# A change to a kernel

A Trainium2 kernel in Tile. Each change is traced through the code before it is run; then its result is given, and at the end why.

## The inputs

From the reference program:

~~~python
D_MODEL = 1024
BATCH = 1
SEQ = 1024
DEPTH = 1
N_HEADS = 8
N_KV_HEADS = 2
HEAD_DIM = 64
Q_WIDTH = N_HEADS * HEAD_DIM
KV_WIDTH = N_KV_HEADS * HEAD_DIM
ROPE_THETA = 500000.0
ROT_FRACTION = 4
IDX_HEADS = 8
IDX_DIM = 64
IDXQ_WIDTH = IDX_HEADS * IDX_DIM
TOPK_MAX = 256
Q_BLOCK = 128
CONV_DIM = 512
CONV_WIDTH = 3
N_BRANCHES = 2
IN_SPLIT_SIZES = (Q_WIDTH, KV_WIDTH, KV_WIDTH, IDXQ_WIDTH, IDX_DIM, IDX_HEADS,
                  CONV_DIM, CONV_DIM, CONV_DIM, N_BRANCHES * D_MODEL)
IN_WIDTH = Q_WIDTH + 2 * KV_WIDTH + IDXQ_WIDTH + IDX_DIM + IDX_HEADS + 3 * CONV_DIM + N_BRANCHES * D_MODEL
N_GROUPS = 4
EXPERTS_PER_GROUP = 8
N_EXPERTS = N_GROUPS * EXPERTS_PER_GROUP
EXPERT_TOPK = 2
D_EXPERT = 512
EXPERT_BLOCK = 128
LN_EPS = 1e-5
DEEPNORM_ALPHA = (2 * DEPTH) ** 0.25
DEEPNORM_BETA = (8 * DEPTH) ** -0.25
kernel_name = "hybrid_dsa_shortconv_hmoe_block"
_drawn_inputs = setup_inputs
def setup_inputs(seed: int = 0) -> dict:
    key = jax.random.key(seed)
    ks = jax.random.split(key, 20)
    nrm = jax.random.normal
    L = DEPTH
    v_lo = Q_WIDTH + KV_WIDTH
    v_hi = v_lo + KV_WIDTH
    w_in = nrm(ks[1], (L, D_MODEL, IN_WIDTH), jnp.float32) * D_MODEL ** -0.5
    w_in = w_in.at[:, :, v_lo:v_hi].multiply(DEEPNORM_BETA)
    return {
        "x": nrm(ks[0], (BATCH, SEQ, D_MODEL), jnp.float32),
        "w_in": w_in,
        "gate_bias": 0.01 * nrm(ks[2], (L, N_BRANCHES * D_MODEL), jnp.float32),
        "w_attn_up": nrm(ks[3], (L, Q_WIDTH, D_MODEL), jnp.float32) * Q_WIDTH ** -0.5 * DEEPNORM_BETA,
        "w_conv_up": nrm(ks[4], (L, CONV_DIM, D_MODEL), jnp.float32) * CONV_DIM ** -0.5 * DEEPNORM_BETA,
        "conv_w": nrm(ks[5], (L, CONV_WIDTH, CONV_DIM), jnp.float32) * CONV_WIDTH ** -0.5,
        "w_out": nrm(ks[6], (L, D_MODEL, D_MODEL), jnp.float32) * D_MODEL ** -0.5 * DEEPNORM_BETA,
        "ln1_g": 1.0 + 0.02 * nrm(ks[7], (L, D_MODEL), jnp.float32),
        "ln1_b": 0.02 * nrm(ks[8], (L, D_MODEL), jnp.float32),
        "router_group_w": nrm(ks[9], (L, D_MODEL, N_GROUPS), jnp.float32) * D_MODEL ** -0.5,
        "router_group_b": 0.01 * nrm(ks[10], (L, N_GROUPS), jnp.float32),
        "router_expert_w": nrm(ks[11], (L, N_GROUPS, D_MODEL, EXPERTS_PER_GROUP), jnp.float32) * D_MODEL ** -0.5,
        "router_expert_b": 0.01 * nrm(ks[12], (L, N_GROUPS, EXPERTS_PER_GROUP), jnp.float32),
        "w_gate_e": nrm(ks[13], (L, N_EXPERTS, D_MODEL, D_EXPERT), jnp.float32) * D_MODEL ** -0.5,
        "w_up_e": nrm(ks[14], (L, N_EXPERTS, D_MODEL, D_EXPERT), jnp.float32) * D_MODEL ** -0.5,
        "w_down_e": nrm(ks[15], (L, N_EXPERTS, D_EXPERT, D_MODEL), jnp.float32) * D_EXPERT ** -0.5 * DEEPNORM_BETA,
        "ln2_g": 1.0 + 0.02 * nrm(ks[16], (L, D_MODEL), jnp.float32),
        "ln2_b": 0.02 * nrm(ks[17], (L, D_MODEL), jnp.float32),
    }
def setup_inputs(seed=0):
    import zlib
    import numpy as np
    out = dict(_drawn_inputs(seed))
    spreads = {}
    factors = {'gate_bias': 41.528,
     'w_attn_up': 3.267,
     'router_group_b': 8.0,
     'router_expert_b': 21.19,
     'ln2_g': 8.152,
     'ln2_b': 8.206}
    for name, (base, spread) in spreads.items():
        noise = np.random.default_rng([zlib.crc32(name.encode()), seed]).standard_normal(out[name].shape)
        drawn = base * np.exp(spread * noise) if base else spread * noise
        out[name] = __import__('jax').numpy.asarray(drawn.astype(out[name].dtype))
    for name, factor in factors.items():
        out[name] = (out[name] * factor).astype(out[name].dtype)
    return out
~~~

## The kernel

This version passes the check below. Parts that the changes do not touch are left out, as marked.

~~~python
import math
from contextlib import ExitStack, contextmanager
import numpy as np
import concourse.bass as bass
import concourse.tile as tile
from concourse import mybir
F32 = mybir.dt.float32
F32R = mybir.dt.float32r
I16 = mybir.dt.int16
U16 = mybir.dt.uint16
I32 = mybir.dt.int32
AF = mybir.ActivationFunctionType
OP = mybir.AluOpType
AX = mybir.AxisListType
P = 128
S = 1024
D = 1024
KT = D // P
NB = S // P
NH = 8
HD = 64
NE = 32
DE = 512
TOPK = 256
LN_EPS = 1e-5
ALPHA = 2.0 ** 0.25
NEG = -1.0e30
NOVF = 15
QUOTA = {"w": 5, "c": 8, "a": 3, "g": 3}
LATE = 20000
AHEAD = 2
BATCH = 6
SPARE = (5, 6, 11)
SPAGES = 8
PREFETCH = 6
FINE = 10
ORDER = (2, 3, 6, 7, 0, 1, 4, 5)
EARLY_OUT = 5
OUT_STEP = 2
SIG = 2
ATH = 1
ROWS_AT = (0, 4)
HOLD = 50
NSQ = 2
OHB = 8
SQT = "g"
E1 = 1
MEMS = 1
G0 = 2
LO0 = 2
ATAG = "c"
OUT_AT = 3
NT = 3
LAST = 4
DVE_NORM = ()
POOL_NORM = ()
FAST = ()
FINISH = {}
LAG = 3
EARLY_FIN = False
ACT_SUB = True
YTAG = {29: "aa", 30: "ac", 31: "cw"}
MINFILL = 400.
MINFILL0 = 500.
FILLEND = 32
ET = mybir.EngineType
def build(tc, I, out):
    nc = tc.nc
    es = ExitStack()
    PSUM = bass.MemoryType.PSUM
    const = es.enter_context(tc.tile_pool(name="const", bufs=1))
    dram = es.enter_context(tc.tile_pool(name="dram", bufs=1, space=bass.MemoryType.DRAM))
    ot_d = dram.tile([P, 4, S], F32, name="ot_d")
    qn_d = dram.tile([S, 512], F32, name="qn_d")
    ga_d = dram.tile([8, P, S], F32, name="ga_d")
    gc_d = dram.tile([8, P, S], F32, name="gc_d")
    h1_d = dram.tile([S, D], F32, name="h1_d")
    y_d = dram.tile([S, D], F32, name="y_d")
    def iota(shape, pattern, base, mult, name, pool=None):
        t = (pool or const).tile(shape, F32, name=name)
        nc.gpsimd.iota(t, pattern=pattern, base=base, channel_multiplier=mult,
                       allow_small_or_imprecise_dtypes=True)
        return t
    bias01 = const.tile([P, 2 * P], F32, name="bias01")
    diff = bias01[:, P:]
    nc.gpsimd.iota(diff, pattern=[[1, P]], base=0, channel_multiplier=-1, allow_small_or_imprecise_dtypes=True)
    identr = const.tile([P, P], F32R, name="identr")
# ... lines 88 to 91 left out
    wis = const.tile([P, NB, 8], F32, name="wis")
    big = es.enter_context(tc.tile_pool(name="big", bufs=16))
    pg = es.enter_context(tc.tile_pool(name="pg", bufs=1))
    def page(name, shape=(P, 1024), dt=F32, tag="w"):
        return pg.tile(list(shape), dt, name=name, tag=tag, bufs=QUOTA[tag])
    def prio(offset):
        @contextmanager
        def g():
            tc.cur_priority += offset
            yield
            tc.cur_priority -= offset
        return g()
    def slot(name, shape=(P, 1024), dt=F32R):
        return big.tile(list(shape), dt, name=name, tag="er")
    def part(name, shape, tag, bufs, dt=F32, pool=None):
        return (pool or kv).tile(list(shape), dt, name=name, tag=tag, bufs=bufs)
    exps = {}
    def split(src, hi, lo, hi_eng="act", lo_eng="dve"):
        if hi_eng == "act":
            exps["last"] = nc.scalar.activation(hi, src, AF.Copy).ins
        else:
            nc.vector.tensor_copy(hi, src)
        eng = nc.vector if lo_eng == "dve" else nc.gpsimd
        i = eng.tensor_tensor(lo, src, hi.bitcast(F32), op=OP.subtract)
        if lo_eng == "dve":
            exps["lo"] = i.ins
    def load_split(src, r, h, l, lo_eng="dve"):
        nc.sync.dma_start(r, src)
        split(r, h, l, lo_eng=lo_eng)
    def mm3(ps, sh, sl, mh, ml, start, stop):
        nc.tensor.matmul(ps, sh, mh, start=start, stop=False)
        nc.tensor.matmul(ps, sh, ml, start=False, stop=False)
        return nc.tensor.matmul(ps, sl, mh, start=False, stop=stop).ins
    dp = ExitStack()
    ps = dp.enter_context(tc.tile_pool(name="ps", bufs=2, space=PSUM))
    def psf(name, shape=(P, 512), tag="f", dt=F32):
        return ps.tile(list(shape), dt, name=name, tag=tag, bufs={"f": 2, "l": 3, "tr": 2, "pv": 1}[tag])
    d0 = ExitStack()
    kv = d0.enter_context(tc.tile_pool(name="kv", bufs=1))
    def load_pair(name, i, cols, tag, w, rtag="w"):
        r = page("wr", [P, 2, cols], tag=rtag)
        h = page("wh", [P, 2, cols], F32R, tag)
        l = page("wl", [P, 2, cols], F32R, tag)
        load_split(I[name][:, 2 * i:2 * i + 2], r, h, l)
        w[0].extend((h[:, 0], h[:, 1]))
        w[1].extend((l[:, 0], l[:, 1]))
# ... lines 138 to 148 left out
    cosb = const.tile([P, NB, 16], F32, name="cosb")
    nc.sync.dma_start(cosb, I["rope"][0])
    sinb = const.tile([P, NB, 16], F32, name="sinb")
    nc.sync.dma_start(sinb, I["rope"][1])
    gbias = const.tile([P, 16], F32, name="gbias")
    nc.sync.dma_start(gbias, I["gate_bias"])
    cw = const.tile([P, 4, 3], F32, name="cw")
    nc.sync.dma_start(cw, I["conv_w"])
    kT = kv.tile([P, 4, S], F32R, name="kT")
    kiT = [page("kiT", dt=F32R, tag="g") for _ in range(2)]
    vhl = kv.tile([P, NB, 2, P], F32R, name="vhl")
    def load_nat(name, cols, tags):
        w = [], []
        for i in range(4):
            load_pair(name, i, cols, tags[i], w, "wg"[i % 2])
        return w
    def proj_nat(w, cols, t):
        p = psf("pj")
        for k in range(KT):
            mm3(p[:, :cols], xh[k][:, t * P:(t + 1) * P], xl[k][:, t * P:(t + 1) * P], w[0][k], w[1][k],
                k == 0, k == KT - 1)
        return p
    def rope(n, t, heads):
        c = cosb[:, t, :][:, None, :].to_broadcast([P, heads, 16])
        s0 = sinb[:, t, 0:8][:, None, :].to_broadcast([P, heads, 8])
        s1 = sinb[:, t, 8:16][:, None, :].to_broadcast([P, heads, 8])
        a = kv.tile([P, 8, 16], F32, name="ropea", tag="ropea", bufs=1)
        b = kv.tile([P, 8, 16], F32, name="ropeb", tag="ropeb", bufs=1)
        a, b = a[:, :heads], b[:, :heads]
        nc.gpsimd.tensor_tensor(b[:, :, 0:8], n[:, :, 8:16], s0, op=OP.mult)
        nc.gpsimd.tensor_tensor(b[:, :, 8:16], n[:, :, 0:8], s1, op=OP.mult)
        nc.gpsimd.tensor_tensor(a, n[:, :, 0:16], c, op=OP.mult)
        nc.gpsimd.tensor_tensor(n[:, :, 0:16], a, b, op=OP.add)
    def stack(n, flip=0):
        st = page("st", [P, NH, 2, HD], F32R, "a")
        n3 = n.rearrange("p (h d) -> p h d", h=NH)
        for a, h0, h1 in ((0, 0, NH - flip), (1, NH - flip, NH)):
            if h1 > h0:
                nc.vector.tensor_copy(st[:, h0:h1, a], n3[:, h0:h1])
                nc.gpsimd.tensor_tensor(st[:, h0:h1, 1 - a], n3[:, h0:h1], st[:, h0:h1, a].bitcast(F32),
                                        op=OP.subtract)
        return st
    def stack_T(st, qT, half):
        tr = psf("tr", (P, 4, P), "tr", F32R)
        for h in range(4):
            nc.tensor.transpose(tr[:, h], st[:, 4 * half + h].rearrange("p a d -> p (a d)"), identr)
        nc.scalar.activation(qT[:, 4 * half:4 * half + 4], tr, AF.Copy)
# ... lines 196 to 222 left out
    for t in range(2, NB):
# ... lines 224 to 229 left out
        for half in range(2):
            stack_T(st, qT, half)
        L = (t + 1) * P
        sc = kv.tile([P, L], F32, name=f"score{t}")
# ... lines 234 to 256 left out
    keys = kv.tile([P, 18 * P], U16, name="keys")
    def topk(blocks):
        ng = len(blocks)
        V = nc.vector
        def tmp(name, dt=F32):
            return const.tile([P, ng], dt, name=f"{name}{blocks[0]}")
        cnt, acc, neg, sg, off, need = [tmp(n) for n in ("cnt", "acc", "neg", "sg", "off", "need")]
        hi, lo, msk = [tmp(n, I32) for n in ("thi", "tlo", "msk")]
        L = [(t + 1) * P for t in blocks]
        key = [keys[:, sum(L[:i]):sum(L[:i + 1])] for i in range(ng)]
        def count(op, dt, c, o):
            for i in range(ng):
                V.tensor_scalar(junk[:, :L[i]], key[i].bitcast(dt), c[:, i:i + 1], None, op0=op, op1=OP.add,
                                accum_out=o[:, i:i + 1])
        def descend(name, base, dt, above=None):
            c = tmp(name)
            V.memset(c, base + 32768.0)
            for bit in range(15, -1, -1):
                count(OP.is_ge, dt, c, cnt)
                if above is not None:
                    V.tensor_tensor(cnt, cnt, above, op=OP.add)
                step = float(1 << bit)
                V.tensor_scalar(acc, cnt, TOPK - 0.5, step, op0=OP.is_ge, op1=OP.mult)
                V.scalar_tensor_tensor(c, acc, -step / 2 if bit else -1.0, c, op0=OP.add, op1=OP.add)
            return c
# ... lines 282 to 287 left out
        above = tmp("above")
        count(OP.is_gt, I16, th, above)
        V.tensor_scalar(neg, th, 0.0, None, op0=OP.is_lt)
        V.tensor_scalar(sg, neg, -2.0, 1.0, op0=OP.mult, op1=OP.add)
        V.tensor_scalar(off, neg, 65535.0, None, op0=OP.mult)
# ... lines 293 to 299 left out
        V.tensor_scalar(msk, neg, 32767.0, None, op0=OP.mult)
        V.tensor_tensor(hi, hi, msk, op=OP.bitwise_xor)
        V.tensor_scalar(hi, hi, 16, None, op0=OP.logical_shift_left)
        V.tensor_tensor(tl, tl, sg, op=OP.mult)
        V.tensor_tensor(lo, tl, off, op=OP.add)
        V.tensor_tensor(hi, hi, lo, op=OP.bitwise_or)
        for i, t in enumerate(blocks):
            s = score[t]
            T = hi.bitcast(F32)[:, i:i + 1]
# ... lines 309 to 316 left out
    def load_col(j, rtag="a"):
        r = page("cr", [P, KT, P], tag=rtag)
        h = page("ch", [P, KT, P], F32R)
        l = page("cl", [P, KT, P], F32R)
        load_split(I["w_ct"][j], r, h, l, "pool")
        return h, l
    def proj_col(j, use):
        h, l = load_col(j)
        for n in range(2):
            c = slice(n * 512, n * 512 + 512)
            p = psf("pc")
            for k in range(KT):
                mm3(p, h[:, k], l[:, k], xh[k][:, c], xl[k][:, c], k == 0, k == KT - 1)
            use(p, c)
    def load_up(name, j, late=False):
        w = page("uw", [P, 2, 4, P], F32R)
        r = page("ur", [P, 4, P], tag="a") if late else part("ur", [P, 4, P], "u", 2)
        load_split(I[name][j], r, w[:, 0], w[:, 1], "pool")
        return w
    convh, convl = [], []
    conv_y = {}
    def conv_in(i):
        cc = page("cc", tag="g")
        proj_col(3 * i, lambda p, c: nc.scalar.activation(cc[:, c], p, AF.Copy))
        proj_col(3 * i + 1, lambda p, c: nc.vector.tensor_tensor(cc[:, c], p, cc[:, c], op=OP.mult))
        y = page("y", tag="g")
        nc.vector.tensor_scalar(y, cc, cw[:, i, 2:3], None, op0=OP.mult)
        nc.vector.scalar_tensor_tensor(y[:, 1:], cc[:, :S - 1], cw[:, i, 1:2], y[:, 1:], op0=OP.mult, op1=OP.add)
        nc.vector.scalar_tensor_tensor(y[:, 2:], cc[:, :S - 2], cw[:, i, 0:1], y[:, 2:], op0=OP.mult, op1=OP.add)
        conv_y[i] = y
    def conv_out(i):
        y = conv_y[i]
        h = page("convh", dt=F32R, tag="c")
        l = page("convl", dt=F32R, tag="c")
        def gated(p, c):
            nc.vector.tensor_tensor(y[:, c], p, y[:, c], op=OP.mult)
            split(y[:, c], h[:, c], l[:, c], lo_eng="pool")
        proj_col(3 * i + 2, gated)
        convh.append(h)
        convl.append(l)
    def up_half(uw, xh, xl, n, p):
        for k in range(4):
            yield mm3(p, uw[:, 0, k], uw[:, 1, k], xh(k), xl(k), k == 0, k == 3)
    def gconv_tile(j):
        uw = load_up("w_cu", j)
        g = page("g", tag="g")
        proj_col(12 + j, lambda p, c: nc.scalar.activation(g[:, c], p, AF.Sigmoid, bias=gbias[:, 8 + j:9 + j],
                                                           scale=1.0))
        for n in range(2):
            c = slice(n * 512, n * 512 + 512)
            p = psf("pu")
            for _ in up_half(uw, lambda k: convh[k][:, c], lambda k: convl[k][:, c], n, p):
                pass
            nc.vector.tensor_tensor(g[:, c], p, g[:, c], op=OP.mult)
        nc.sync.dma_start(gc_d[j], g)
# ... lines 372 to 386 left out
    def load_att(i, c, h, l, tag):
        load_split(ot_d[:, 2 * i:2 * i + 2, c], page("ar", [P, 2, 512], tag=tag)[:, :, :c.stop - c.start], h, l)
# ... lines 389 to 418 left out
    def att_query(b):
        qn = part("aqn", [P, 512], "ah", 2)
        nc.sync.dma_start(qn, qn_d[b * P:(b + 1) * P, :])
        st = stack(qn, 4)
        qTs[b] = page("qT", [P, NH, P], F32R, "a")
        for half in range(2):
            yield 512
            stack_T(st, qTs[b], half)
    probs = {}
    def att_probs(b, hp):
        L = (b + 1) * P
# ... lines 430 to 462 left out
        def products(k0, n):
            for i, w in enumerate(halves[k0]):
                if i:
                    yield 256 * n
                for kk in range(n):
                    k = k0 + kk
                    nc.tensor.matmul(o, vhl[:, k, g], w[:, kk].rearrange("p a q -> p (a q)"), start=k + i == 0,
                                     stop=k == b and i == 1)
# ... lines 471 to 497 left out
    tensor_order.enter_context(tc.manual_schedule(engines={ET.PE}))
# ... lines 499 to 503 left out
    for i in range(FILLEND):
        const_w = MINFILL if i >= 8 else MINFILL0
        if i < len(units):
            L = (units[i][0] + 1) * P
# ... lines 508 to 560 left out
    ovr = es.enter_context(tc.tile_pool(name="ovr", bufs=1, side="right"))
    sp = es.enter_context(tc.tile_pool(name="sp", bufs=SPAGES, side="right"))
    dr = ExitStack()
    rt = dr.enter_context(tc.tile_pool(name="rt", bufs=1, side="right"))
    wr = rt.tile([P, KT, 36], F32, name="wr")
    nc.sync.dma_start(wr, I["w_router"])
    rb = rt.tile([P, 36], F32, name="rb")
    nc.sync.dma_start(rb, I["b_router"].to_broadcast([P, 36]))
    lgt = rt.tile([P, NB, 36], F32, name="lgt")
    ones = rt.tile([P, P], F32, name="ones")
    nc.vector.memset(ones, 1.0)
    woh, wol = {}, {}
    def spage(name, dt=F32):
        return sp.tile([P, 1024], dt, name=name, tag="p")
    def load_out(i):
        if i in (2, 3, 6, 7):
            h, l = spage("woh", F32R), spage("wol", F32R)
        else:
            h = page("woh", dt=F32R, tag="w" if i in (4, 5) else "c")
            l = page("wol", dt=F32R, tag="w" if i in (4, 5) else "c")
        load_split(I["w_out"][:, i], page("wor", tag="c"), h, l)
        woh[i], wol[i] = h, l
    def norm_params(pool, i):
        g = pool("lng")
        nc.sync.dma_start(g, I["ln"][2 * i:2 * i + 1].to_broadcast([P, D]))
        b = pool("lnb")
        nc.sync.dma_start(b, I["ln"][2 * i + 1:2 * i + 2].to_broadcast([P, D]))
        return g, b
    def layer_norm(s, st, g, b, o, sq):
        nc.vector.tensor_scalar(st[:, 1:2], st[:, 0:1], -1.0 / D, None, op0=OP.mult)
        nc.scalar.activation(sq, s, AF.Square, bias=st[:, 1:2], scale=1.0, accum_out=st[:, 2:3])
        nc.vector.scalar_tensor_tensor(o, s, st[:, 1:2], g, op0=OP.add, op1=OP.mult)
        nc.vector.tensor_scalar(st[:, 3:4], st[:, 2:3], 1.0 / D, LN_EPS, op0=OP.mult, op1=OP.add)
        exps["sqrt"] = nc.scalar.activation(st[:, 4:5], st[:, 3:4], AF.Sqrt).ins
        nc.vector.reciprocal(st[:, 5:6], st[:, 4:5])
        for c in (slice(0, D // 2), slice(D // 2, D)):
            exps["h1"] = nc.vector.scalar_tensor_tensor(o[:, c], o[:, c], st[:, 5:6], b[:, c], op0=OP.mult,
                                                        op1=OP.add).ins
# ... lines 599 to 605 left out
    raw0 = [page("er", tag=t) for t in "wcc"] + [rt.tile([P, 1024], F32, name="er")]
# ... lines 607 to 612 left out
    upper = rt.tile([P, P], F32, name="upper")
    nc.gpsimd.iota(upper, pattern=[[1, P]], base=0, channel_multiplier=-1, allow_small_or_imprecise_dtypes=True)
    nc.vector.tensor_scalar(upper, upper, 0.0, None, op0=OP.is_gt)
    V = nc.vector
    gates = const.tile([P, 2, NB], F32, name="gates")
    M = [ovr.tile([P, NB, NE], F32, name=f"M{k}") for k in range(2)]
    R = [rt.tile([P, NB, 2, NE], F32, name=f"R{k}") for k in range(2)]
    msum = rt.tile([P, NB, NE], F32, name="msum")
    mpre = rt.tile([P, NB + 1, NE], F32, name="mpre")
    pos = ovr.tile([P, 2, NB], F32, name="pos")
    V.memset(mpre[:, 0], 0.0)
    early = rt.tile([P, 2 * NE], F32, name="early")
    def choose(b0, b1, inline):
        n = b1 - b0
        bs = slice(b0, b1)
        def small(name, shape):
            return rt.tile([P] + list(shape), F32, name=f"{name}{b0}")
        def first_max(vals, m, name):
            mxv = small(name + "m", [n])
            V.tensor_reduce(mxv, vals, axis=AX.X, op=OP.max)
            eq = small(name + "q", [n, m])
            V.tensor_tensor(eq, vals, mxv[:, :, None].to_broadcast([P, n, m]), op=OP.is_equal)
            V.scalar_tensor_tensor(eq, eq, -64.0, iota32[:, :m][:, None, :].to_broadcast([P, n, m]), op0=OP.mult,
                                   op1=OP.add)
            ix = small(name + "i", [n])
            V.tensor_reduce(ix, eq, axis=AX.X, op=OP.min)
            return mxv, ix
        def onehot(o, ix, m, base):
            V.scalar_tensor_tensor(o, ix[:, :, None].to_broadcast([P, n, m]), base,
                                   iota32[:, :m][:, None, :].to_broadcast([P, n, m]), op0=OP.add, op1=OP.is_equal)
            return o
# ... lines 644 to 655 left out
        def odds():
            ge = small("ge", [n, 4])
            V.tensor_tensor(ge, gl, gmax[:, :, None].to_broadcast([P, n, 4]), op=OP.subtract)
            V.tensor_tensor(v1, v1, v0, op=OP.subtract)
            nc.scalar.activation(ge, ge, AF.Exp)
            nc.scalar.activation(v1, v1, AF.Exp)
            return ge
# ... lines 663 to 671 left out
        def weights(ge):
            pgrp = small("pgrp", [n])
            V.tensor_reduce(pgrp, ge, axis=AX.X, op=OP.add)
            V.tensor_scalar(v0, v1, 1.0, None, op0=OP.add)
            V.tensor_tensor(v0, v0, pgrp, op=OP.mult)
            V.reciprocal(gates[:, 0, bs], v0)
            V.tensor_tensor(gates[:, 1, bs], gates[:, 0, bs], v1, op=OP.mult)
            for k in range(2):
                exps["R"] = nc.gpsimd.tensor_tensor(R[k][:, bs, 1], M[k][:, bs],
                                                    gates[:, k, bs][:, :, None].to_broadcast([P, n, NE]),
                                                    op=OP.mult).ins
        def places():
# ... lines 684 to 696 left out
            for t in range(b0, b1):
                for k in range(2):
                    ohs[t, k] = rt.tile([P, P], F32, name="oh", tag="oh", bufs=OHB)
                    V.tensor_scalar(ohs[t, k], iota128, pos[:, k, t:t + 1], None, op0=OP.is_equal)
            return ohs
        def collect(p, ohs):
            for i, (t, k) in enumerate(ohs):
                nc.tensor.matmul(p[:, 0:2 * NE], ohs[t, k], R[k][:, t].rearrange("p a e -> p (a e)"),
                                 start=i == 0, stop=i == len(ohs) - 1)
        return places, odds, weights, collect
    xns, h1s, mixed = {}, {}, {}
    def mix_step(t, n, k):
        cs, c = slice(t % 2 * P, t % 2 * P + P), slice(n * 512, n * 512 + 512)
        m = mt[t // 2][k // 2][:, k % 2]
        mm3(mixed[t, n], m[:, 0, cs], m[:, 1, cs], woh[k][:, c], wol[k][:, c],
            k == ORDER[0], k == ORDER[-1])
    def mix(t, between):
        xn = xns[t] = page("xn", tag="g")
        nc.sync.dma_start(xn, I["x"][t * P:(t + 1) * P, :])
        st = part("lnst", [P, 8], "lnst", 2, pool=pg)
        if t == 0:
            for n in range(2):
                for u in range(2):
                    mixed[u, n] = psf("mix", tag="f" if u and n else "l")
            for k in ORDER:
                for u in range(2):
                    for n in range(2):
                        mix_step(u, n, k)
        for n in range(2):
            c = slice(n * 512, n * 512 + 512)
            if t > 1:
                mixed[t, n] = psf("mix", tag="l")
                for k in ORDER:
                    mix_step(t, n, k)
            V.scalar_tensor_tensor(xn[:, c], xn[:, c], ALPHA, mixed.pop((t, n)), op0=OP.mult, op1=OP.add,
                                   accum_out=st[:, 6 + n:7 + n])
            if n == 0:
                between()
        V.tensor_tensor(st[:, 0:1], st[:, 6:7], st[:, 7:8], op=OP.add)
        h1 = h1s[t] = page("h1", tag="a")
        layer_norm(xn, st, g1, b1, h1, page("sq", tag=SQT))
        nc.sync.dma_start(h1_d[t * P:(t + 1) * P, :], h1)
    hTs = {}
    def turn(t):
        h1, xn = h1s.pop(t), xns.pop(t)
        hT = hTs[t] = page("h1T", [P, KT, P], tag="a")
        for half in range(2):
            tr = psf("tr", (P, 4, P), "tr")
            for k in range(4):
                kk = 4 * half + k
                nc.tensor.transpose(tr[:, k], h1[:, kk * P:(kk + 1) * P], ident)
            if half and t == NB - 1:
                exps["turned"] = V.tensor_copy(hT[:, 4:8], tr).ins
            else:
                exps["turn"] = nc.scalar.activation(hT[:, 4 * half:4 * half + 4], tr, AF.Copy).ins
        with tc.issue_after(exps["turn"]):
            nc.scalar.activation(xn, h1, AF.Copy, scale=ALPHA)
        nc.sync.dma_start(y_d[t * P:(t + 1) * P, :], xn)
    def logits(t):
        hT = hTs.pop(t)
        p = psf("pj")
        for k in range(KT):
            nc.tensor.matmul(p[:, :36], hT[:, k], wr[:, k], start=k == 0, stop=k == KT - 1)
        V.tensor_tensor(lgt[:, t], p[:, :36], rb, op=OP.add)
    gidx = const.tile([P, NE], I32, name="gidx")
    gate = const.tile([P, NE], F32, name="gate")
    for t in range(NB):
        mix(t, lambda: turn(max(0, t - 1 - (t == 2))) if t > 1 else None)
        for u in range(0 if t == 2 else t - 1, t) if t > 1 else ():
            if u == 1 and t == 2:
                turn(1)
            logits(u)
        if t == BATCH:
            places, odds, weights, collect = choose(0, BATCH, False)
    ohs = places()
    with tc.issue_after(exps["sqrt"]):
        ge = odds()
    turn(NB - 1)
    logits(NB - 1)
    with tc.issue_after(exps["turned"]):
        weights(ge)
    pe = psf("pe", tag="pv")
# ... lines 779 to 783 left out
    def mpage(name, shape=(P, 1024), dt=F32, tag="m", bufs=5):
        return mg.tile(list(shape), dt, name=name, tag=tag, bufs=bufs)
    xg = {}
    def token_rows(i):
        xg[i] = page("xg", tag="a")
        nc.gpsimd.memset(xg[i], 0.0)
    raw, parts, xT, gu, act, hT = {}, {}, {}, {}, {}, {}
    def w_load(i, e, c, load):
        raw[e, c] = [spage("er") if i in SPARE else slot("er", dt=F32) for _ in range(4)]
        for j, r in enumerate(raw[e, c]):
            load(r, c, j)
    lo_tags = []
    def lo_page(j):
        if not lo_tags:
            lo_tags.extend("wwwgwwgg")
        return page("el", dt=F32R, tag=lo_tags.pop(0))
    def split_hi(e, c, j0, j1):
        if j0 == 0:
            parts[e, c] = [], []
        for j in range(j0, j1):
            parts[e, c][0].append(page("eh", dt=F32R, tag="c"))
            nc.scalar.activation(parts[e, c][0][j], raw[e, c][j], AF.Copy)
    def split_lo(e, c, engines):
        hi, lo = parts[e, c]
        r = raw[e, c]
        for eng in engines:
            j = len(lo)
            lo.append(lo_page(j))
            eng.tensor_tensor(lo[j], r[j], hi[j].bitcast(F32), op=OP.subtract)
        if len(lo) == 4:
            raw.pop((e, c))
    def w_split(e, c, pool=True):
        r = raw.pop((e, c))
        hi, lo = parts[e, c] = [], []
        for j in range(4):
            hi.append(page("eh", dt=F32R, tag="c"))
            lo.append(lo_page(j))
            split(r[j], hi[j], lo[j], lo_eng="pool" if pool and j == 3 else "dve")
        exps["ws"], exps["wv"] = exps["last"], exps["lo"]
    def gather(e, gi):
        nc.gpsimd.indirect_dma_start(out=xg[e % 3], out_offset=None, in_=h1_d,
                                     in_offset=bass.IndirectOffsetOnAxis(ap=gi, axis=0),
                                     bounds_check=S - 1, oob_is_err=False)
    def tokens_T(e):
        xT[e] = [mpage(n, [P, KT, P], F32R, "m", 5) for n in ("exh", "exl")]
        for half in range(2):
            tr = ps2.tile([P, 4, P], F32, name="etr", tag="etr")
            for k in range(4):
                kk = 4 * half + k
                nc.tensor.transpose(tr[:, k], xg[e % 3][:, kk * P:(kk + 1) * P], ident)
            split(tr, xT[e][0][:, 4 * half:4 * half + 4], xT[e][1][:, 4 * half:4 * half + 4])
    def gate_up(e, c, half):
        if half == 0:
            gu[e, c] = ps2.tile([P, DE], F32, name=f"gu{c}", tag=f"gu{c}")
        hi, lo = parts[e, c]
        for k in range(4 * half, 4 * half + 4):
            cs = slice((k % 2) * DE, (k % 2 + 1) * DE)
            mm3(gu[e, c], xT[e][0][:, k], xT[e][1][:, k], hi[k // 2][:, cs], lo[k // 2][:, cs], k == 0, k == KT - 1)
        if half == 0:
            return
        p = gu.pop((e, c))
        if c == 0:
            act[e] = mpage("sg", [P, DE], F32, "s", 2)
            nc.scalar.activation(act[e], p, AF.Sigmoid)
        V.tensor_tensor(act[e], p, act[e], op=OP.mult)
    def hidden_T(e):
        hT[e] = mpage("hT", [P, 2, 4, P], F32R, "m", 5)
        tr = ps2.tile([P, 4, P], F32, name="etr", tag="etr")
        for k in range(4):
            nc.tensor.transpose(tr[:, k], act[e][:, k * P:(k + 1) * P], ident)
        split(tr, hT[e][:, 0], hT[e][:, 1])
    def down(e, gt, between=None):
        py = [ps2.tile([P, 512], F32, name="py", tag="py", bufs=2) for _ in range(2)]
        hi, lo = parts[e, 2]
        for k in range(4):
            if between is not None:
                between(k)
            for n in range(2):
                cs = slice(n * 512, n * 512 + 512)
                mm3(py[n], hT[e][:, 0, k], hT[e][:, 1, k], hi[k][:, cs], lo[k][:, cs], k == 0, k == 3)
        if between is not None:
            between(4)
        yo = spage("yo")
        if e == NE - 1:
            keep(e, py, gt)
        for n in range(2):
            nc.scalar.activation(yo[:, n * 512:n * 512 + 512], py[n], AF.Copy, scale=gt)
        return yo
    def scatter(yo, si):
        nc.gpsimd.indirect_dma_start(out=y_d, out_offset=bass.IndirectOffsetOnAxis(ap=si, axis=0),
                                     in_=yo, in_offset=None, bounds_check=S - 1, oob_is_err=False, compute_op=OP.add)
    late = {}
    def keep(e, yo, gt=None):
        oh = spage("loh", F32R)
        yh, yl = (page("yh", [P, 2, 512], F32R, t) for t in YTAG[e])
        V.tensor_scalar(oh, iota_s, gidxf[:, e:e + 1], None, op0=OP.is_equal)
        for n in range(2):
            c = slice(n * 512, n * 512 + 512)
            if gt is None:
                with tc.issue_after(exps["ws"]), tc.issue_after(exps["wv"]):
                    split(yo[:, c], yh[:, n], yl[:, n])
            else:
                nc.scalar.activation(yh[:, n], yo[n], AF.Copy, scale=gt)
                V.scalar_tensor_tensor(yl[:, n], yo[n], gt, yh[:, n].bitcast(F32), op0=OP.mult, op1=OP.subtract)
        late[e] = oh, yh, yl
    sums = {}
    def products(t, which):
        for n in range(2):
            for i in which:
                if i == 0:
                    sums[t, n] = ps2.tile([P, DE], F32, name=f"gu{n}", tag=f"gu{n}")
                oh, yh, yl = late[NE - NT + i][:3]
                for w in (yh, yl):
                    nc.tensor.matmul(sums[t, n], oh[:, t * P:(t + 1) * P], w[:, n], start=i == 0 and w is yh,
                                     stop=i == NT - 1 and w is yl)
    def load_expert(e):
        def load(r, c, j):
            nc.sync.dma_start(r, I["w_e"][e][:, 1024 * (4 * c + j):1024 * (4 * c + j + 1)])
        return load
    chunks = [(0, 0)]
    for e in range(NE - 1):
        chunks += [(e, 1), (e + 1, 0), (e, 2)]
    chunks[-1:] = [(NE - 1, 1), (NE - 2, 2), (NE - 1, 2)]
    def next_load(i):
        if i < len(chunks):
            w_load(i, *chunks[i], load_expert(chunks[i][0]))
    raw[chunks[0]] = raw0
    for i in range(1, PREFETCH):
        next_load(i)
    with tc.manual_schedule(engines={ET.PE, ET.DVE, ET.Activation, ET.Pool}):
        G = nc.gpsimd
        with tc.issue_after(exps["sqrt"]):
            split_hi(*chunks[0], 0, 2)
        with tc.issue_after(exps["turn"]):
            split_hi(*chunks[0], 2, 4)
        for i in range(MEMS):
            token_rows(i)
        split_lo(*chunks[0], [G] * G0)
        with tc.issue_after(exps["R"]):
            split_lo(*chunks[0], [G] * (4 - G0))
            split_hi(*chunks[1], 0, 4)
        places, odds, weights, collect = choose(BATCH, NB, True)
        ohs = places()
        pi = psf("pi", tag="l")
        collect(pi, ohs)
        split_lo(*chunks[1], [G] * E1)
        V.tensor_tensor(gidx, pi[:, 0:NE], early[:, 0:NE], op=OP.add)
        V.tensor_tensor(gate, pi[:, NE:2 * NE], early[:, NE:2 * NE], op=OP.add)
        for e in range(3):
            if e >= MEMS:
                token_rows(e)
            gather(e, gidx[:, e:e + 1])
        pc = psf("pj")
        nc.tensor.matmul(pc[:, :NE], ones, mpre[:, NB], start=True, stop=True)
        cnts = ovr.tile([P, NE], F32, name="cnts")
        V.tensor_copy(cnts, pc[:, :NE])
        dr.close()
        mg = d2.enter_context(tc.tile_pool(name="mg", bufs=1, side="right"))
        ovp = d2.enter_context(tc.tile_pool(name="ovp", bufs=1, side="right"))
        dp.close()
        ps2 = d2.enter_context(tc.tile_pool(name="ps2", bufs=2, space=PSUM))
        split_lo(*chunks[1], [V] * (4 - E1))
        tokens_T(0)
    def rows_first(k):
        if k in ROWS_AT:
            for t in range(2):
                products(t, [ROWS_AT.index(k)])
    meanwhile = {NE - 2: lambda k: hidden_T(NE - 1) if k == 2 else None, NE - 1: rows_first}
    tensor_order = ExitStack()
    tensor_order.enter_context(tc.manual_schedule(engines={ET.PE}))
    if True:
        for i, (e, c) in enumerate(chunks):
            if i == HOLD:
                g2, b2 = norm_params(lambda n: slot(n, dt=F32), 1)
                sqs = [slot("sq", dt=F32) for _ in range(NSQ)]
                for sq in sqs:
                    V.memset(sq[:, 0:1], 0.0)
            next_load(i + PREFETCH)
            if i + 2 < len(chunks):
                w_split(*chunks[i + 2], i + 2 < len(chunks) - LAST)
            if c == 2:
                yo = down(e, gate[:, e:e + 1], meanwhile.get(e))
                if e < NE - NT:
                    scatter(yo, gidx[:, e:e + 1])
                else:
                    if e < NE - 1:
                        keep(e, yo)
                    late[e] += yo,
                continue
            gate_up(e, c, 0)
            if c == 0 and e > 0:
                hidden_T(e - 1)
            if c == 1:
                if e == NE - NT - 1:
                    iota_s = spage("iota_s")
                    nc.gpsimd.iota(iota_s, pattern=[[1, S]], base=0, channel_multiplier=0,
                                   allow_small_or_imprecise_dtypes=True)
                    gidxf = const.tile([P, NE], F32, name="gidxf")
                    V.tensor_copy(gidxf, gidx)
                if e + 1 < NE:
                    tokens_T(e + 1)
                if e + 3 < NE:
                    gather(e + 3, gidx[:, e + 3:e + 4])
            gate_up(e, c, 1)
    warm = const.tile([P, 1], F32, name="warm")
    eps = const.tile([P, 1], F32, name="eps")
    V.memset(eps, LN_EPS)
    def second_norm(rows):
        ys = [slot("yr", dt=F32) for t in range(NB)]
        sts = [mg.tile([P, 8], F32, name="lnst", tag="lnst", bufs=NB) for t in range(NB)]
        for t, y in enumerate(ys):
            nc.sync.dma_start(y, y_d[t * P:(t + 1) * P, :])
        def add(t, n):
            y, c = ys[t], slice(n * 512, n * 512 + 512)
            V.scalar_tensor_tensor(y[:, c], sums[t, n], 1.0, y[:, c], op0=OP.mult, op1=OP.add,
                                   accum_out=sts[t][:, 6 + n:7 + n])
        def square(t):
            y, st, sq = ys[t], sts[t], sqs[t % NSQ]
            if rows:
                V.tensor_scalar(st[:, 1:2], st[:, 6:7], st[:, 7:8], -1.0 / D, op0=OP.add, op1=OP.mult)
            else:
                nc.scalar.activation(sq, y, AF.Copy, accum_out=st[:, 0:1])
                V.tensor_scalar(st[:, 1:2], st[:, 0:1], -1.0 / D, None, op0=OP.mult)
            nc.scalar.activation(sq, y, AF.Square, bias=st[:, 1:2], scale=1.0, accum_out=st[:, 2:3])
        def root(t):
            st = sts[t]
            nc.scalar.activation(st[:, 4:5], st[:, 2:3], AF.Sqrt, bias=eps, scale=1.0 / D)
        def scale(t):
            y, st = ys[t], sts[t]
            if t in DVE_NORM:
                V.scalar_tensor_tensor(y, y, st[:, 1:2], g2, op0=OP.add, op1=OP.mult)
            elif ACT_SUB:
                nc.scalar.activation(y, y, AF.Identity, bias=st[:, 1:2], scale=1.0)
                nc.gpsimd.tensor_tensor(y, y, g2, op=OP.mult)
            else:
                nc.gpsimd.scalar_tensor_tensor(y, y, st[:, 1:2], g2, op0=OP.add, op1=OP.mult)
        def finish(t):
            y, st = ys[t], sts[t]
            if t in POOL_NORM:
                nc.scalar.activation(y, y, AF.Copy, scale=st[:, 5:6])
                nc.gpsimd.tensor_tensor(y, y, b2, op=OP.add)
            else:
                V.scalar_tensor_tensor(y, y, st[:, 5:6], b2, op0=OP.mult, op1=OP.add)
            nc.sync.dma_start(out[t * P:(t + 1) * P, :], y)
        for t in range(NB + LAG):
            if t >= LAG:
                V.reciprocal(sts[t - LAG][:, 5:6], sts[t - LAG][:, 4:5])
            if t < NB and rows:
                products(t, range(NT - 1 if t < 2 else 0, NT))
                add(t, 0)
                add(t, 1)
            if EARLY_FIN and t >= LAG:
                finish(t - LAG)
            if t < NB:
                square(t)
                root(t)
                scale(t)
            if not EARLY_FIN and t >= LAG:
                finish(t - LAG)
    with tc.manual_schedule(engines={ET.DVE, ET.Activation, ET.Pool}):
        nc.scalar.activation(warm, act[NE - 1][:, 0:1], AF.Sqrt, scale=0.0)
        second_norm([late[e] for e in late])
    tensor_order.close()
    nbx = ovr.tile([P, NE], F32, name="nbx")
    nbi = ovr.tile([P, NE], I32, name="nbi")
    V.tensor_scalar(nbi, cnts, 127.0, None, op0=OP.add)
    V.tensor_scalar(nbi, nbi, 7, None, op0=OP.arith_shift_right)
    V.tensor_scalar(nbx, nbi, -1.0, 0.0, op0=OP.add, op1=OP.max)
    oend = const.tile([P, NE], F32, name="oend")
    V.tensor_tensor_scan(oend, nbx, nbx, 0.0, op0=OP.add, op1=OP.bypass)
    obase = ovr.tile([P, NE], F32, name="obase")
    V.tensor_tensor(obase, oend, nbx, op=OP.subtract)
    ovs = const.tile([P, 2, NB], F32, name="ovs")
    ovm = ovr.tile([P, 2, NB], F32, name="ovm")
    for k in range(2):
        tmp = ovr.tile([P, NB, NE], F32, name="tmpo", tag="tmpo")
        V.tensor_tensor(tmp, M[k], obase[:, None, :].to_broadcast([P, NB, NE]), op=OP.mult)
        V.tensor_reduce(ovs[:, k], tmp, axis=AX.X, op=OP.add)
    V.scalar_tensor_tensor(ovs, ovs, 128.0, pos, op0=OP.mult, op1=OP.add)
    V.tensor_scalar(ovm, pos, 128.0, None, op0=OP.is_ge)
    V.scalar_tensor_tensor(ovs, ovs, -127.0, ovm, op0=OP.add, op1=OP.mult)
    V.tensor_scalar(ovs, ovs, -1.0, None, op0=OP.add)
    nov = const.tile([P, 1], I32, name="nov")
    V.tensor_copy(nov, oend[:, NE - 1:NE])
    it = const.tile([P, 1], F32, name="it")
    V.memset(it, 0.0)
    dg = const.tile([P, 2, NB, 2], F32, name="dg")
# ... lines 1071 to 1075 left out
    with tc.For_i(0, n_over, 1):
        ov = ovp.tile([P, 2 * NB], F32, name="ov", tag="ov")
        sc_ = ovp.tile([P, 4], F32, name="osc", tag="osc")
        V.tensor_scalar(sc_[:, 0:1], it, -128.0, None, op0=OP.mult)
        V.tensor_scalar(ov, ovs.rearrange("p k t -> p (k t)"), sc_[:, 0:1], None, op0=OP.add)
        po = ps2.tile([P, DE], F32, name="gu0", tag="gu0")
        for i in range(2 * NB):
            oh = ovp.tile([P, P], F32, name="oh2", tag="oh2", bufs=2)
# ... lines 1084 to 1086 left out
        oi = ovp.tile([P, 16], I32, name="oi", tag="oi")
        og = ovp.tile([P, 4], F32, name="og", tag="og")
        V.tensor_scalar(oi[:, 0:1], po[:, 0:1], 2.0 * S, None, op0=OP.add)
        V.tensor_copy(og[:, 0:1], po[:, 1:2])
        em = ovp.tile([P, NE], F32, name="em", tag="em")
        V.tensor_scalar(em, oend, it, None, op0=OP.is_le, op1=OP.add, accum_out=sc_[:, 1:2])
# ... lines 1093 to 1095 left out
        def load(r, c, j):
            at = oi[:, 1 + 4 * c + j:2 + 4 * c + j]
            nc.gpsimd.indirect_dma_start(out=r, out_offset=None, in_=w_rows,
                                         in_offset=bass.IndirectOffsetOnAxis(ap=at, axis=0),
                                         bounds_check=NE * P * 12 - 1, oob_is_err=False)
        token_rows(0)
        gather(0, oi[:, 0:1])
        for c in range(3):
            w_load(c, 0, c, load)
        tokens_T(0)
        for c in range(2):
            w_split(0, c)
# ... lines 1108 to 1117 left out
        V.tensor_scalar(it, it, 1.0, None, op0=OP.add)
# ... lines 1119 to 1124 left out
    def tiled(m):
        return c(m.reshape(-1, P, m.shape[1]).transpose(1, 0, 2))
# ... lines 1127 to 1153 left out
    half = 8
# ... lines 1155 to 1160 left out
def kernel(**inputs):
    import concourse.bacc as _bacc
    from concourse.bass_utils import run_bass_kernel_spmd as _run
    arrays = pack(inputs)
    nc = _bacc.Bacc("TRN2", target_bir_lowering=False, num_devices=1)
    I = {n: nc.dram_tensor(f"in_{n}", a.shape, mybir.dt.from_np(a.dtype), kind="ExternalInput").ap()
         for n, a in arrays.items()}
    out = nc.dram_tensor("out_h", (S, D), F32, kind="ExternalOutput").ap()
    with tile.TileContext(nc, schedule_with_timeline_sim=True) as tc:
        build(tc, I, out)
    r = _run(nc, [{f"in_{n}": a for n, a in arrays.items()}], core_ids=[0])
    return r.results[0]["out_h"].reshape(1, S, D)
~~~

## The check

Each version is built for the chip and then run in the instruction-level simulator with its race detector on. The run must end, and the outputs must be finite and agree with the reference within bounds. A version can fail by a data race, a semaphore race, a deadlock, NaN or inf, wrong values, a read of memory that it has not written, or a refusal by the build. The simulator fills memory that was never written with NaN and refuses most reads of bytes that still belong to an earlier tile. Tile gives a tile its slot at its first write; tiles of one tag take their slots in the order in which the code first writes them, while other ready work may be reordered; a deadlock over slots is found when the kernel is built. The race detector takes semaphore waits and drains, with what follows from them, as order. Queue order serves between TensorE's matmuls and transposes, except in the row-tile case below; on another engine it does not order a compute instruction's write after an earlier compute instruction's read, whatever the distance. It also counts as data races, when nothing orders them, two engines on one PSUM bank and 32-partition quadrant, reads included; two matmuls from different row tiles of one tiling mode into one bank and quadrant; and two Pool instructions in which different Q7 cores both read or both write the same 16 partitions, the cores being counted from each operand's start partition. A wait on an engine's compute instruction covers its earlier compute instructions. Most reads of SBUF or PSUM bytes last written under another tensor's name are refused, padding included.

## Change 1, to the kernel above

~~~diff
--- before.py
+++ after.py
@@ -812,14 +812,14 @@
             eng.tensor_tensor(lo[j], r[j], hi[j].bitcast(F32), op=OP.subtract)
         if len(lo) == 4:
             raw.pop((e, c))
-    def w_split(e, c, pool=True):
-        r = raw.pop((e, c))
-        hi, lo = parts[e, c] = [], []
-        for j in range(4):
+    def w_split(e, c, j0=0, j1=4):
+        hi, lo = parts.setdefault((e, c), ([], []))
+        for j in range(j0, j1):
             hi.append(page("eh", dt=F32R, tag="c"))
             lo.append(lo_page(j))
-            split(r[j], hi[j], lo[j], lo_eng="pool" if pool and j == 3 else "dve")
-        exps["ws"], exps["wv"] = exps["last"], exps["lo"]
+            split(raw[e, c][j], hi[j], lo[j])
+        if j1 == 4:
+            raw.pop((e, c))
     def gather(e, gi):
         nc.gpsimd.indirect_dma_start(out=xg[e % 3], out_offset=None, in_=h1_d,
                                      in_offset=bass.IndirectOffsetOnAxis(ap=gi, axis=0),
@@ -832,7 +832,7 @@
                 kk = 4 * half + k
                 nc.tensor.transpose(tr[:, k], xg[e % 3][:, kk * P:(kk + 1) * P], ident)
             split(tr, xT[e][0][:, 4 * half:4 * half + 4], xT[e][1][:, 4 * half:4 * half + 4])
-    def gate_up(e, c, half):
+    def gate_up(e, c, half, later=None):
         if half == 0:
             gu[e, c] = ps2.tile([P, DE], F32, name=f"gu{c}", tag=f"gu{c}")
         hi, lo = parts[e, c]
@@ -842,17 +842,23 @@
         if half == 0:
             return
         p = gu.pop((e, c))
-        if c == 0:
-            act[e] = mpage("sg", [P, DE], F32, "s", 2)
-            nc.scalar.activation(act[e], p, AF.Sigmoid)
-        V.tensor_tensor(act[e], p, act[e], op=OP.mult)
+        def evict():
+            if c == 0:
+                act[e] = mpage("sg", [P, DE], F32, "s", 2)
+                nc.scalar.activation(act[e], p, AF.Silu)
+            else:
+                V.tensor_tensor(act[e], p, act[e], op=OP.mult)
+        if later is None:
+            evict()
+        else:
+            later.append(evict)
     def hidden_T(e):
         hT[e] = mpage("hT", [P, 2, 4, P], F32R, "m", 5)
         tr = ps2.tile([P, 4, P], F32, name="etr", tag="etr")
         for k in range(4):
             nc.tensor.transpose(tr[:, k], act[e][:, k * P:(k + 1) * P], ident)
         split(tr, hT[e][:, 0], hT[e][:, 1])
-    def down(e, gt, between=None):
+    def down(e, gt, between=None, later=None):
         py = [ps2.tile([P, 512], F32, name="py", tag="py", bufs=2) for _ in range(2)]
         hi, lo = parts[e, 2]
         for k in range(4):
@@ -864,10 +870,15 @@
         if between is not None:
             between(4)
         yo = spage("yo")
-        if e == NE - 1:
-            keep(e, py, gt)
-        for n in range(2):
-            nc.scalar.activation(yo[:, n * 512:n * 512 + 512], py[n], AF.Copy, scale=gt)
+        def evict():
+            if e == NE - 1:
+                keep(e, py, gt)
+            for n in range(2):
+                nc.scalar.activation(yo[:, n * 512:n * 512 + 512], py[n], AF.Copy, scale=gt)
+        if later is None:
+            evict()
+        else:
+            later.append(evict)
         return yo
     def scatter(yo, si):
         nc.gpsimd.indirect_dma_start(out=y_d, out_offset=bass.IndirectOffsetOnAxis(ap=si, axis=0),
@@ -880,8 +891,7 @@
         for n in range(2):
             c = slice(n * 512, n * 512 + 512)
             if gt is None:
-                with tc.issue_after(exps["ws"]), tc.issue_after(exps["wv"]):
-                    split(yo[:, c], yh[:, n], yl[:, n])
+                split(yo[:, c], yh[:, n], yl[:, n])
             else:
                 nc.scalar.activation(yh[:, n], yo[n], AF.Copy, scale=gt)
                 V.scalar_tensor_tensor(yl[:, n], yo[n], gt, yh[:, n].bitcast(F32), op0=OP.mult, op1=OP.subtract)
@@ -949,9 +959,10 @@
             for t in range(2):
                 products(t, [ROWS_AT.index(k)])
     meanwhile = {NE - 2: lambda k: hidden_T(NE - 1) if k == 2 else None, NE - 1: rows_first}
+    pending = []
     tensor_order = ExitStack()
     tensor_order.enter_context(tc.manual_schedule(engines={ET.PE}))
-    if True:
+    with tc.manual_schedule(engines={ET.DVE, ET.Activation, ET.Pool}):
         for i, (e, c) in enumerate(chunks):
             if i == HOLD:
                 g2, b2 = norm_params(lambda n: slot(n, dt=F32), 1)
@@ -959,32 +970,40 @@
                 for sq in sqs:
                     V.memset(sq[:, 0:1], 0.0)
             next_load(i + PREFETCH)
-            if i + 2 < len(chunks):
-                w_split(*chunks[i + 2], i + 2 < len(chunks) - LAST)
+            ahead = chunks[i + 2] if i + 2 < len(chunks) else None
+            if c == 1 and e + 1 < NE:
+                tokens_T(e + 1)
+            due, pending = pending, []
+            for f in due:
+                f()
+            if c == 1 and e + 3 < NE:
+                gather(e + 3, gidx[:, e + 3:e + 4])
+            if ahead:
+                w_split(*ahead, 0, 1)
             if c == 2:
-                yo = down(e, gate[:, e:e + 1], meanwhile.get(e))
+                yo = down(e, gate[:, e:e + 1], meanwhile.get(e), pending if e < NE - 1 else None)
                 if e < NE - NT:
-                    scatter(yo, gidx[:, e:e + 1])
+                    pending.append(lambda e=e, yo=yo: scatter(yo, gidx[:, e:e + 1]))
+                elif e < NE - 1:
+                    pending.append(lambda e=e, yo=yo: keep(e, yo))
+                    pending.append(lambda e=e, yo=yo: late.__setitem__(e, late[e] + (yo,)))
                 else:
-                    if e < NE - 1:
-                        keep(e, yo)
                     late[e] += yo,
+            else:
+                gate_up(e, c, 0)
+                if c == 0 and e > 0:
+                    hidden_T(e - 1)
+            if ahead:
+                w_split(*ahead, 1, 4)
+            if c == 2:
                 continue
-            gate_up(e, c, 0)
-            if c == 0 and e > 0:
-                hidden_T(e - 1)
-            if c == 1:
-                if e == NE - NT - 1:
-                    iota_s = spage("iota_s")
-                    nc.gpsimd.iota(iota_s, pattern=[[1, S]], base=0, channel_multiplier=0,
-                                   allow_small_or_imprecise_dtypes=True)
-                    gidxf = const.tile([P, NE], F32, name="gidxf")
-                    V.tensor_copy(gidxf, gidx)
-                if e + 1 < NE:
-                    tokens_T(e + 1)
-                if e + 3 < NE:
-                    gather(e + 3, gidx[:, e + 3:e + 4])
-            gate_up(e, c, 1)
+            if c == 1 and e == NE - NT - 1:
+                iota_s = spage("iota_s")
+                nc.gpsimd.iota(iota_s, pattern=[[1, S]], base=0, channel_multiplier=0,
+                               allow_small_or_imprecise_dtypes=True)
+                gidxf = const.tile([P, NE], F32, name="gidxf")
+                V.tensor_copy(gidxf, gidx)
+            gate_up(e, c, 1, pending)
     warm = const.tile([P, 1], F32, name="warm")
     eps = const.tile([P, 1], F32, name="eps")
     V.memset(eps, LN_EPS)
~~~

### Trace

1. The diff, hunk by hunk.
 - `w_split` takes `j0, j1`. It touches tags "c", "w", "g" and the raw tiles (tag "er" or "p"). All four low parts go to DVE, and `exps["ws"]`/`exps["wv"]` are no longer set.
 - `gate_up` gets `later`, and its eviction becomes `evict`. Sigmoid plus a multiply becomes one `AF.Silu` for c == 0. It touches PSUM tags gu0/gu1 and tag "s".
 - `down` gets `later`. The scaled copies `py` to `yo` can be deferred; tags "py" and "p".
 - `keep` loses its two `issue_after` guards.
 - The expert loop moves under `tc.manual_schedule(engines={ET.DVE, ET.Activation, ET.Pool})`, with PE already manual. It gets a `pending` list, `tokens_T` and `gather` move to the front, and the split is cut into part 0 and parts 1 to 3.
 - The `i == HOLD` block (`norm_params`, `sqs`, two `V.memset`) keeps its text and place but now falls inside the manual block.

2. Chunk indices. `chunks` is (0,0)=0, then (e,1)=3e+1, (e+1,0)=3e+2, (e,2)=3e+3 up to (29,2)=90. After that come (30,1)=91, (31,0)=92, (31,1)=93, (30,2)=94 and (31,2)=95. That makes 96 chunks.

3. Deferred gate and up evictions: is the data there when read? `gate_up(e,0,1)` appends the Silu, and it runs at the start of the next trip. The product for (e,1) is run at the start of trip (e+1,0), before `hidden_T(e)` in that trip. For the end, (31,1)=93 appends, trip 94 runs it, and `hidden_T(31)` is called inside `down(30)` at k == 2. Each write precedes its read in code. `silu(p) * up` equals the old `sigmoid(p) * p * up`, since the old code applied the multiply by `p` for c == 0 as well.

4. Deferred `py` evictions. `down(e)` at trip 3e+3 is evicted at the start of trip 3e+4, and the next `py` pair is wanted at 3e+6. Tag "py" has 2 slots, so the pair is free by then. For e == 31 `later` is None and the eviction is immediate. `late[30]` is made at the start of trip 95, ahead of `rows_first`, whose `products(t, [1])` reads it. `iota_s` and `gidxf` are written at (28,1)=85, and `keep(29)` runs at the start of trip 91.

5. Could tag "c" (8 slots) block under a fixed ACT order? At trip i, chunks i and i+1 hold 8 high pages. `w_split(*ahead, 0, 1)` needs `hi[0]` of chunk i, whose last readers in this loop are matmuls k = 0, 1 of `gate_up(e, c, 0)`, or for c == 2 the k = 0 matmuls of `down`. PE reaches them after `tokens_T`, whose two "etr" tiles are evicted by ACT and DVE work placed ahead of the split. Parts 2 and 3 need the half-1 matmuls. On PE these follow only `hidden_T`, whose transposes need an "etr" slot already emptied and an `act` already made. Each engine's list advances here.

6. Low pages: `"wwwgwwgg"` gives chunk 2n the tags w,w,w,g and chunk 2n+1 the tags w,w,g,g. That is 5 w and 3 g over two chunks, equal to `QUOTA`. Chunk i+2 repeats chunk i's tags, so each page waits on the same index of chunk i, with the same result as step 5.

7. Tag "m" (5): `tokens_T(e+1)` at the front of trip (e,1) wants 2. Live are `xT[e]` (2) and possibly `hT[e-1]`, whose last reader `down(e-1)` is in the previous trip on PE. 2+1+2 = 5, so it fits.

8. Tag "er" (16 slots) under a fixed DVE order. Trip i calls `next_load(i + PREFETCH)` with 6, and splits chunk i+2. Entering trip 50, loads have been written in code up to chunk 55 (from trip 49) and splits up to chunk 51 (also trip 49). Unsplit are chunks 52, 53, 54 and 55, with 4 tiles each: 16 tiles. Of the chunks, only 5, 6 and 11 (`SPARE`) avoid this tag, and chunk 0 uses `raw0`. All 16 slots are taken.

9. Trip 50 then begins with `if i == HOLD:`. `g2` and `b2` are `slot(...)`, also tag "er", written by DMAs. Next come two `slot("sq", dt=F32)`, first written by `V.memset(sq[:, 0:1], 0.0)`. First writes of a tag go in code order, so the order is chunk 55's four, then g2, b2, sq0, sq1. These four tiles need four slots, and the earliest that can come free are chunk 52's four raw tiles.

10. What frees a chunk 52 raw tile? It has two readers in `split`: the ACT copy `activation(hi, src, AF.Copy)` and `eng.tensor_tensor(lo, src, hi.bitcast(F32), ...)` on `nc.vector`. Both are emitted in trip 50 by `w_split(*ahead, 0, 1)` and `w_split(*ahead, 1, 4)`, after the HOLD block. The DVE reader must finish before any of these slots is released.

11. Is there another way out? DVE is in the manual set, so its subtracts of chunk 52 stand behind the two memsets. The memset of sq0 waits for a third freed slot, and the freed slots wait for those subtracts. The slots of 53 to 55 free later still, through DVE subtracts further on. ACT running ahead frees nothing alone, since the subtract also reads the raw tile. Before the change DVE was not in a manual order in this loop, so ready splits could pass the memset. The cycle does not depend on timing.

12. Does an earlier trip stop first? For i < 50 the "er" demand is only loads. Chunk i+6 waits for chunk i+2's split of the same trip, a DMA wait with no DVE instruction ahead of it that depends on that load. No cycle is found there. The `gather(e + 3, ...)` overwrites `xg[e % 3]`, last read by `tokens_T(e)` in trip (e-1,1), a tracked dependency.

13. Remaining places. Tag "a": `keep(29)` wants two, released by `xg[2]` and `xg[0]` after `tokens_T(29)` and `tokens_T(30)`; both are earlier. `AF.Silu` is a ScalarE function reading PSUM and writing SBUF, which is legal. The loop-body lines under `For_i` are partly left out and are not judged.

14. Weighing: values, races and PSUM use look sound on the printed lines. The certain fault is the slot cycle at trip 50: the DVE memset of `sq` needs an "er" slot that only later DVE subtracts can free. It should be found when the kernel is built, as a deadlock.

Verdict before the run: it deadlocks (chance of passing: 5 in 100).

### Result

The version deadlocked.

~~~text
DeadlockException: Deadlock detected!
Tile eh_7859 (needed by I-7861, InstActivation from kernel.py::111) is waiting for a slot of tag 'c' of pool 'pg' (bufs=8); all of that tag's slots are held by eh_7694, eh_7696, eh_7698, eh_7700, eh_7712, eh_7714, eh_7716, eh_7718.
Tile er_7970 (needed by I-7974, InstDMACopy from kernel.py::911) is waiting for a slot of tag 'er' (without tag= or offset=, a tile's tag is its name) of pool 'big' (bufs=16); all of that tag's slots are held by er_7660, er_7661, er_7662, er_7663, er_7668, er_7669, er_7670, er_7671, er_7676, er_7677, er_7678, er_7679, er_7900, er_7901, er_7902, er_7903.
If the tiles on a line above must be live at the same time, raise bufs= for their tag or give some of them another tag.
  line 1188, in kernel: with tile.TileContext(nc, schedule_with_timeline_sim=True) as tc:
~~~

## Trying a fix

In the message's "c" line, the holders step by two ids, the tile-plus-copy pattern of `split_hi`: they are chunks 0 and 1, so the stop is at trip 0. `eh_7859` is chunk 2's first high page; on the "er" line, `er_7970` is chunk 8 waiting behind chunk 2. `parts.setdefault` sets this off: under `For_i`, `w_split(0, c)` finds the old lists of (0, 0) and (0, 1) and appends behind their four tiles. Likely in left-out lines, the overflow `gate_up` then reads `hi[0]` to `hi[3]`, so the holders live past the expert loop. Each new split must start fresh lists. Separately, steps 9 to 11 stand: at trip 50 the DVE memsets precede the subtracts that free their slots. Pool holds none of those subtracts.

~~~diff
--- before.py
+++ after.py
@@ -814,5 +814,7 @@
             raw.pop((e, c))
     def w_split(e, c, j0=0, j1=4):
-        hi, lo = parts.setdefault((e, c), ([], []))
+        if j0 == 0:
+            parts[e, c] = [], []
+        hi, lo = parts[e, c]
         for j in range(j0, j1):
             hi.append(page("eh", dt=F32R, tag="c"))
@@ -969,5 +971,5 @@
                 sqs = [slot("sq", dt=F32) for _ in range(NSQ)]
                 for sq in sqs:
-                    V.memset(sq[:, 0:1], 0.0)
+                    nc.gpsimd.memset(sq[:, 0:1], 0.0)
             next_load(i + PREFETCH)
             ahead = chunks[i + 2] if i + 2 < len(chunks) else None
~~~

Fresh lists end the first experts' pages at their own matmuls, and the overflow reads its own weights again. At trip 50, g2, b2 and two sq tiles take chunk 52's four slots; Pool may wait there, since that trip's PE, ACT and DVE work needs no later Pool instruction. Afterwards 12 "er" slots hold three chunks, and chunk i + 6 waits for chunk i + 3. Residual risks are `AF.Silu` and another slot cycle under the fixed orders; both seem smaller than the two mended faults. Chance of passing: 74 in 100.

The patched version passed the check.

The run confirms that fresh lists, together with the Pool memsets, build and pass; it was not on a chip. The patch cures the fault and keeps the change, but Pool may wait at trip 50. Neither hunk was run alone, so the run does not show that the memsets had to move. "Likely in left-out lines" was an unneeded guess: the printed `split(raw[e, c][j], hi[j], lo[j])` writes the old pages itself. So "reads its own weights again" misleads: in change 1 too the overflow's splits would have refilled those pages before they are read.

## Why change 1 failed

A tile is released only after all its accessors, and an access that Python reaches through a kept list counts like any other. In the overflow loop `w_split(0, c)` appends new pages at index 4 and up, but its `split` indexes 0 to 3, so it writes the pages of the first chunks. Their last accessor thus stands behind the whole expert loop, which itself needs their slots.

Before the change, `hi, lo = parts[e, c] = [], []` protected these lines: every call started new lists. The release rule is Tile's; the sequence comes from the code and the message.

On a chip. The build stops while the instructions are being ordered, so no program exists and nothing reaches a chip.

The trace in hindsight. Right outcome, but the trace missed the fault that the message reports: steps 8 to 11 and 14 blame the `sq` memsets at trip 50, while the build is already stuck in trip 0.
Step 5, "Each engine's list advances here", is false: chunk 0's pages are accessed again by `w_split(0, c)` in the overflow loop.
Step 6, "with the same result as step 5", falls likewise, since low pages are reused the same way.
Step 12, "No cycle is found there", misses that an earlier trip does stop first. Its "Chunk i+6 waits for chunk i+2's split of the same trip" also fails in early trips, where `SPARE` chunks leave slots free: chunk 8, loaded in trip 2, waits behind chunk 2, which trip 0 splits.
Step 4's trip numbers fail near the end, where `down(30)` is trip 94 and `down(31)` trip 95; its conclusion stands, since the eviction of `down(30)` comes at the start of trip 95.
Step 13 leaves the loop body "not judged", though its `w_split(0, c)` is printed; step 1 omits `setdefault`.
The memset cycle holds on the printed arithmetic (16 slots held by chunks 52 to 55), but no run reached it. The patched version moves both memsets to Pool, so it lacks that cycle.

To carry over. When a change lets a list of tiles outlive the call that filled it, as `setdefault` under a key does, find every later call that reaches the list and check which indices it then touches; a tile keeps its slot until its last access, whichever name or list reaches it.
